# A change to a kernel

A Trainium2 kernel in Tile. Each change is traced through the code before it is run; then its result is given, and at the end why.

## The reference

~~~python
import jax, jax.numpy as jnp
from jax import lax
import numpy as np
D_MODEL = 1024
BATCH = 1
SEQ = 1024
DEPTH = 2
DEC_BATCH = 8
DEC_SEQ = 1
PAST_LEN = 8192
PAGE_SIZE = 128
N_MIXERS = 2
EXPAND = 2
D_INNER = EXPAND * D_MODEL
A_EXPAND_RATIO = 128
A_HEADS = D_MODEL // A_EXPAND_RATIO
A_DK = A_EXPAND_RATIO
A_DV = D_INNER // A_HEADS
A_CHUNK = 64
B_CHUNK = 128
B_GROUPS = 8
B_DG = D_INNER // B_GROUPS
PLE_DIM = 256
N_A = (DEPTH + 1) // 2
N_B = DEPTH // 2
EPS = 1e-6
kernel_name = "hgrn2_chunkmlp_hybrid_step"
def rmsnorm(x, g):
    xf = x.astype(jnp.float32)
    y = xf * lax.rsqrt(jnp.mean(xf * xf, axis=-1, keepdims=True) + EPS)
    return (y * g.astype(jnp.float32)).astype(x.dtype)
def layernorm(x, g, b):
    xf = x.astype(jnp.float32)
    mu = jnp.mean(xf, axis=-1, keepdims=True)
    xc = xf - mu
    y = xc * lax.rsqrt(jnp.mean(xc * xc, axis=-1, keepdims=True) + EPS)
    return (y * g.astype(jnp.float32) + b.astype(jnp.float32)).astype(x.dtype)
def hgrn2_chunkwise(q, k, v, logf, s0):
    B, L = q.shape[0], q.shape[1]
    c = min(A_CHUNK, L)
    n = -(-L // c)
    pad = n * c - L
    def prep(a):
        a = jnp.pad(a.astype(jnp.float32), ((0, 0), (0, pad), (0, 0), (0, 0)))
        return a.reshape(B, n, c, a.shape[2], a.shape[3]).swapaxes(0, 1)
    qc, kc, vc, gc = prep(q), prep(k), prep(v), prep(logf)
    causal = jnp.tril(jnp.ones((c, c), dtype=bool))[None, :, :, None, None]
    def step(S, inp):
        qb, kb, vb, gb = inp
        b = jnp.cumsum(gb, axis=1)
        o_inter = jnp.einsum('bthk,bhkv->bthv', qb * jnp.exp(b), S)
        diff = jnp.where(causal, b[:, :, None] - b[:, None, :], -jnp.inf)
        att = jnp.einsum('bthk,bshk,btshk->btsh', qb, kb, jnp.exp(diff))
        o = o_inter + jnp.einsum('btsh,bshv->bthv', att, vb)
        b_last = b[:, -1]
        k_dec = kb * jnp.exp(b_last[:, None] - b)
        S = jnp.exp(b_last)[..., None] * S + jnp.einsum('bshk,bshv->bhkv', k_dec, vb)
        return S, o
    S, o = lax.scan(step, s0.astype(jnp.float32), (qc, kc, vc, gc))
    o = o.swapaxes(0, 1).reshape(B, n * c, q.shape[2], v.shape[3])[:, :L]
    return o, S
def hgrn2_mixer(h, s0, w_in, lb, g_norm, w_out):
    B, L, _ = h.shape
    proj = h @ w_in
    q, f, i, z = jnp.split(proj, [D_MODEL, 2 * D_MODEL, 2 * D_MODEL + D_INNER], axis=-1)
    q = jax.nn.silu(q).reshape(B, L, A_HEADS, A_DK)
    lbh = lb.astype(jnp.float32).reshape(A_HEADS, A_DK)
    fpre = f.astype(jnp.float32).reshape(B, L, A_HEADS, A_DK)
    logf = jnp.logaddexp(jnp.log(lbh), jnp.log1p(-lbh) + jax.nn.log_sigmoid(fpre))
    k = -jnp.expm1(logf)
    v = i.reshape(B, L, A_HEADS, A_DV)
    o, S = hgrn2_chunkwise(q, k, v, logf, s0)
    o = rmsnorm(o, g_norm).reshape(B, L, D_INNER).astype(h.dtype)
    return (o * jax.nn.silu(z)) @ w_out, S
def chunk_mlp_mixer(h, w_in, ln_g, ln_b, w_sp, b_sp, w_out):
    B, L, _ = h.shape
    proj = h @ w_in
    u, v, z = jnp.split(proj, 3, axis=-1)
    u = jax.nn.gelu(u)
    v = layernorm(jax.nn.gelu(v), ln_g, ln_b)
    c = B_CHUNK
    n = -(-L // c)
    pad = n * c - L
    vc = jnp.pad(v, ((0, 0), (0, pad), (0, 0))).reshape(B, n, c, B_GROUPS, B_DG)
    w = jnp.where(jnp.tril(jnp.ones((c, c), dtype=bool))[None], w_sp, 0.0)
    s = jnp.einsum('gts,bnsgd->bntgd', w, vc) + b_sp.T[None, None, :, :, None]
    s = s.reshape(B, n * c, D_INNER)[:, :L]
    y = (u * s * jax.nn.silu(z)) @ w_out
    v_tail = v[:, ((L - 1) // c) * c:]
    return y, v_tail
def trunk(x, p, s_hgrn, lbs, norm_mix, w_in_a, gnorm_a, w_out_a, w_in_b, ln_v_g, ln_v_b,
          w_spatial, b_spatial, w_out_b, norm_ple, w_ple_gate, w_ple_proj, norm_final):
    h = x
    new_s, new_v = [], []
    for i in range(DEPTH):
        j = i // N_MIXERS
        hn = rmsnorm(h, norm_mix[i])
        if i % N_MIXERS == 0:
            y, S = hgrn2_mixer(hn, s_hgrn[j], w_in_a[j], lbs[j], gnorm_a[j], w_out_a[j])
            new_s.append(S)
        else:
            y, vt = chunk_mlp_mixer(hn, w_in_b[j], ln_v_g[j], ln_v_b[j], w_spatial[j], b_spatial[j], w_out_b[j])
            new_v.append(vt)
        h = h + y
        gate = jax.nn.sigmoid(rmsnorm(h, norm_ple[i]) @ w_ple_gate[i])
        h = h + gate * (p[i] @ w_ple_proj[i])
    return rmsnorm(h, norm_final), jnp.stack(new_s), jnp.stack(new_v)
def setup_inputs(seed: int = 0) -> dict:
    key = jax.random.key(seed)
    ks = jax.random.split(key, 24)
    nrm = jax.random.normal
    f32 = jnp.float32
    return {
        "x_prompt": nrm(ks[0], (BATCH, SEQ, D_MODEL), f32),
        "x_sample": nrm(ks[1], (DEC_BATCH, DEC_SEQ, D_MODEL), f32),
        "state_hgrn": nrm(ks[2], (N_A, DEC_BATCH, A_HEADS, A_DK, A_DV), f32),
        "p_prompt": nrm(ks[3], (DEPTH, BATCH, SEQ, PLE_DIM), f32),
        "p_sample": nrm(ks[4], (DEPTH, DEC_BATCH, DEC_SEQ, PLE_DIM), f32),
        "norm_mix": 1.0 + 0.05 * nrm(ks[5], (DEPTH, D_MODEL), f32),
        "w_in_a": nrm(ks[6], (N_A, D_MODEL, 3 * D_INNER), f32) * D_MODEL ** -0.5,
        "lb_logits": nrm(ks[7], (N_A, A_HEADS * A_DK), f32),
        "gnorm_a": 1.0 + 0.05 * nrm(ks[8], (N_A, A_DV), f32),
        "w_out_a": nrm(ks[9], (N_A, D_INNER, D_MODEL), f32) * D_INNER ** -0.5,
        "w_in_b": nrm(ks[10], (N_B, D_MODEL, 3 * D_INNER), f32) * D_MODEL ** -0.5,
        "ln_v_g": 1.0 + 0.05 * nrm(ks[11], (N_B, D_INNER), f32),
        "ln_v_b": 0.02 * nrm(ks[12], (N_B, D_INNER), f32),
        "w_spatial": nrm(ks[13], (N_B, B_GROUPS, B_CHUNK, B_CHUNK), f32) * B_CHUNK ** -0.5,
        "b_spatial": 1.0 + 0.1 * nrm(ks[14], (N_B, B_GROUPS, B_CHUNK), f32),
        "w_out_b": nrm(ks[15], (N_B, D_INNER, D_MODEL), f32) * D_INNER ** -0.5,
        "norm_ple": 1.0 + 0.05 * nrm(ks[16], (DEPTH, D_MODEL), f32),
        "w_ple_gate": nrm(ks[17], (DEPTH, D_MODEL, D_MODEL), f32) * D_MODEL ** -0.5,
        "w_ple_proj": nrm(ks[18], (DEPTH, PLE_DIM, D_MODEL), f32) * PLE_DIM ** -0.5,
        "norm_final": 1.0 + 0.05 * nrm(ks[19], (D_MODEL,), f32),
    }
def reference(x_prompt, x_sample, state_hgrn, p_prompt, p_sample, norm_mix, w_in_a, lb_logits,
              gnorm_a, w_out_a, w_in_b, ln_v_g, ln_v_b, w_spatial, b_spatial, w_out_b,
              norm_ple, w_ple_gate, w_ple_proj, norm_final):
    lb_cum = jnp.cumsum(jax.nn.softmax(lb_logits.astype(jnp.float32), axis=0), axis=0)
    lbs = lb_cum - lb_cum[0:1]
    s_zero = jnp.zeros((N_A, x_prompt.shape[0], A_HEADS, A_DK, A_DV), jnp.float32)
    y_prompt, state_hgrn_prompt, chunk_v_prompt = trunk(
        x_prompt, p_prompt, s_zero, lbs, norm_mix, w_in_a, gnorm_a, w_out_a, w_in_b, ln_v_g, ln_v_b,
        w_spatial, b_spatial, w_out_b, norm_ple, w_ple_gate, w_ple_proj, norm_final)
    y_sample, state_hgrn_sample, chunk_v_sample = trunk(
        x_sample, p_sample, state_hgrn, lbs, norm_mix, w_in_a, gnorm_a, w_out_a, w_in_b, ln_v_g, ln_v_b,
        w_spatial, b_spatial, w_out_b, norm_ple, w_ple_gate, w_ple_proj, norm_final)
    return (y_prompt, y_sample, state_hgrn_prompt, state_hgrn_sample, chunk_v_prompt, chunk_v_sample)
_drawn_inputs = setup_inputs
def setup_inputs(seed=0):
    import zlib
    import numpy as np
    out = dict(_drawn_inputs(seed))
    spreads = {}
    factors = {'ln_v_b': 2.907, 'norm_ple': 5.219}
    for name, (base, spread) in spreads.items():
        noise = np.random.default_rng([zlib.crc32(name.encode()), seed]).standard_normal(out[name].shape)
        drawn = base * np.exp(spread * noise) if base else spread * noise
        out[name] = __import__('jax').numpy.asarray(drawn.astype(out[name].dtype))
    for name, factor in factors.items():
        out[name] = (out[name] * factor).astype(out[name].dtype)
    return out
~~~

## The kernel

This version passes the check below. Parts that the changes do not touch are left out, as marked.

~~~python
import itertools
from contextlib import ExitStack
import concourse.bass as bass
import concourse.tile as tile
from concourse import mybir
from concourse._compat import with_exitstack
F32 = mybir.dt.float32
F32R = mybir.dt.float32r
I32 = mybir.dt.int32
U8 = mybir.dt.uint8
AF = mybir.ActivationFunctionType
ALU = mybir.AluOpType
PSUM = bass.MemoryType.PSUM
DRAM = bass.MemoryType.DRAM
P = 128
D = 1024
KT = D // P
SEQ = 1024
NS = 8
T = SEQ + NS
DI = 2048
MI = DI // P
NH = 8
DV = 256
PD = 256
EPS = 1e-6
CLAMP = 2.0 ** -26
PRI = 400
NWARM = 12
ZQ = 7
# ... lines 31 to 39 stand in the diff
NT = (3, 3, 2)
CH = (0, 1, 2)
class Ticks:
    def __init__(self):
        self.now = 0
        self.procs = []
    def spawn(self, gen, delay=0):
        self.procs.append([self.now + delay, None, gen])
    def tick(self):
        self.now += 1
        for p in list(self.procs):
            self._run(p)
    def _run(self, p):
        while p in self.procs and self.now >= p[0] and (p[1] is None or p[1]()):
            try:
                y = next(p[2])
            except StopIteration:
                self.procs.remove(p)
# ... lines 58 to 65 left out
def trunk_kernel(ctx, tc, xT, st, pT, nrm, wina, lbl, gna, wouta, winb, lng, lnb, lngr, lnbr,
                 wsp, bsp, woutb, wgate, wproj, cst, msk,
                 yT, so_p, so_s, cv_p, cv_s):
    nc = tc.nc
    V, A, G, PE = nc.vector, nc.scalar, nc.gpsimd, nc.tensor
    ctx.enter_context(tc.manual_schedule(engines={mybir.EngineType.PE}))
    tk = Ticks()
    def pool(stack, name, bufs=1, **kw):
        return stack.enter_context(tc.tile_pool(name=name, bufs=bufs, reuse_waits="tile", **kw))
    cp = pool(ctx, "const")
    dram = ctx.enter_context(tc.tile_pool(name="dram", bufs=1, space=DRAM))
    wp = pool(ctx, "wts", 2)
    pp = pool(ctx, "psum", space=PSUM)
    p2 = [None]
    ident = cp.tile([P, P], F32, name="ident")
    mhalf = cp.tile([P, 8], F32, name="mhalf")
    V.memset(mhalf, -0.5)
    ones = cp.tile([P, P], F32, name="ones")
    g32 = cp.tile([P, 5, KT], F32, name="g32")
    ozd = [dram.tile([P, MI, W[c]], F32, name=f"ozd{c}") for c in CH]
    ppd = [[dram.tile([P, T], F32, name=f"ppd{l}_{m}") for m in range(KT)] for l in range(2)]
    with ExitStack() as s:
# ... lines 88 to 94 left out
        for _ in range(NWARM):
# ... lines 96 to 101 left out
    order += [("Z", 32 + 2 * h) for h in range(1, NH - 1)]
    for h in range(NH):
        order += [("a", 8 + h), ("a", h)] * (h > 0) + [("a", 16 + 2 * h), ("a", 17 + 2 * h)]
    order += [("a", 30 + 2 * NH), ("a", 31 + 2 * NH), ("p", 0, 1)]
# ... lines 106 to 115 left out
    loaded = {}
    ws, nst = [None], [0]
    def split_weights(src, width, names, pl):
        hi = pl.tile([P, width], F32R, name=names[0], **names[2])
        lo = pl.tile([P, width], F32R, name=names[1], **names[2])
        A.copy(hi, src)
        V.tensor_tensor(lo, src, hi.bitcast(F32), ALU.subtract)
        return hi, lo
    PLAIN = ("whi", "wlo", {})
    SUMS = ("shi", "slo", dict(bufs=4))
    staged = {}
    def fetch_weights(n):
        src = wsrc[order[n][0]]
        for i in order[n][1:]:
            src = src[i]
        staged[n] = wp.tile([P, 1024], F32, name="wstg")
        nc.sync.dma_start(staged[n], src)
    def load(n, wait=False):
        if n >= len(order) or n in loaded or wait and order[n][0] == "B":
            return
        if order[n][0][0].isupper():
            loaded[n] = load_unit(*order[n])
            return
        if n not in staged:
            fetch_weights(n)
        stg = staged.pop(n)
        with tc.high_priority(offset=PRI if order[n][:2] == ("p", 1) or order[n][0] in ("b", "g") else 0):
            loaded[n] = split_weights(stg, 1024, PLAIN, wp)
    def load_unit(key, m, f=None):
        a = []
        for _ in range(2):
            third = key != "Z" and nst[0] % 3 == 2
            a.append(ws[0].tile([P, 1024], F32, name="wstg3", bufs=1) if third else
                     wp.tile([P, 1024], F32, name="wstg"))
            nst[0] += key != "Z"
        with tc.high_priority(offset=0 if f is None else PRI):
# ... lines 152 to 154 left out
        w0 = split_weights(a[0], 1024, PLAIN, wp)
        t = ws[0].tile([P, 512], F32, name="ssum", bufs=2)
        eng = G if key == "B" else V
        eng.tensor_tensor(t, a21, a22, ALU.add)
        s1 = split_weights(t, 512, SUMS, ws[0])
        eng.tensor_tensor(t, t, a11, ALU.subtract)
        s2 = split_weights(t, 512, SUMS, ws[0])
        t3 = ws[0].tile([P, 512], F32, name="ssum", bufs=2)
        eng.tensor_tensor(t3, a11, a21, ALU.subtract)
        s3 = split_weights(t3, 512, SUMS, ws[0])
        eng.tensor_tensor(t, a12, t, ALU.subtract)
        s4 = split_weights(t, 512, SUMS, ws[0])
        w1 = split_weights(a[1], 1024, PLAIN, wp)
        return w0, w1, (s1, s2, s3, s4)
    taken = [0]
    def take(*key):
        n = taken[0]
        assert order[n] == key, (order[n], key)
        load(n)
        if order[n:n + 2] == [("p", 0, 1), ("oa", 0, 0)]:
            fetch_weights(n + 1)
        else:
            load(n + 1, key[0] == "b")
        taken[0] += 1
        return loaded[n]
    last, rest = {}, {}
    def split(hi, lo, src, eng=V):
        last["split"] = A.copy(hi, src)
        last["lo"] = eng.tensor_tensor(lo, src, hi.bitcast(F32), ALU.subtract)
    def mm3(ps, wh, wl, xh, xl, first, last, more=False):
        PE.matmul(ps, wh, xh, start=first, stop=False, skip_group_check=more)
        PE.matmul(ps, wh, xl, start=False, stop=False, skip_group_check=more)
        PE.matmul(ps, wl, xh, start=False, stop=last, skip_group_check=more)
    def blk(t, j):
        return t[:, j * P:(j + 1) * P]
    def rsqrt(sp, e, n):
        y = sp.tile([P, n], F32, name=f"rsq{n}", bufs=2)
        G.tensor_tensor(y, e, mhalf[:, :n], ALU.pow)
        return y
    def drain(fill=None, per=0):
        while tk.procs:
# ... lines 196 to 198 left out
                if y is None:
                    break
                n += y
            tk.tick()
    def accum_sq(sp, ssq, src, first, last, w, eng=G, own=False):
        if first:
            A.activation(ssq, src, AF.Square)
            return
        sq = sp.tile([P, 384], F32, name="sql", bufs=1) if last or own else sp.tile([P, 384], F32, name="tmp", bufs=4)
        if last:
            with tc.high_priority(offset=PRI):
                A.activation(sq[:, :w], src, AF.Square)
                if w == W[2]:
                    rest["sq"] = sq
                else:
                    V.tensor_tensor(ssq, ssq, sq[:, :w], ALU.add)
# ... lines 215 to 234 stand in the diff
        for i in range(NT[c] + (c == 2)):
# ... lines 236 to 258 stand in the diff
        ps = pp.tile([P, 512], F32, name="ps_proj", tag="mm", bufs=3)
        for k in range(KT):
            mm3(ps[:, :W[c]], blk(wh, k), blk(wl, k), xh[:, k, :], xl[:, k, :], k == 0, k == KT - 1)
# ... lines 262 to 274 stand in the diff
            A.copy(ph[c], stg)
        V.tensor_tensor(pl[c], stg, ph[c].bitcast(F32), ALU.subtract)
    def places(stg):
        n = [0]
        def place(c, mm):
            pl_, tag, bufs = stg[n[0] % len(stg)]
            n[0] += 1
# ... lines 282 to 288 stand in the diff
                for k in range(2):
# ... lines 290 to 296 stand in the diff
    def load_split(hi, lo, src, stg):
        nc.sync.dma_start(stg, src)
        split(hi, lo, stg)
    def load_zt(zt, parts, stage, n=2, lag=0, tie=True, behind=None):
        todo = [(ozd[c][:, k0 + k:k0 + k + n, :], *(x[:, k:k + n, :] for x in zt[c, k0][:2]), W[c])
                for c, k0 in parts for k in range(0, zt[c, k0][2], n)]
        return load_list(todo, stage, lag, tie, behind)
    def load_list(todo, stage, lag=0, tie=True, behind=None):
        stg = []
        def fetch(i):
            if i < len(todo):
                stg.append(stage(todo[i][3]))
                last["zt"] = nc.sync.dma_start(stg[i], todo[i][0])
        for i in range(len(todo) + lag):
            if not lag:
                fetch(i)
            if i >= lag:
                _, zh, zl, _ = todo[i - lag]
                first = behind and behind()
                with tc.issue_after(first.ins) if first else ExitStack():
                    hi = A.copy(zh, stg[i - lag])
                if tie:
                    tc.keep_in_program_order(hi)
                with tc.issue_after(rest["sum"].ins) if first and "sum" in rest else ExitStack():
                    V.tensor_tensor(zl, stg[i - lag], zh.bitcast(F32), ALU.subtract)
# ... lines 322 to 328 left out
    def run(gen):
        for _ in gen:
            pass
    def out_half(ps, wt, zt, c, hf):
        for k in range(8):
            k0 = max(q for cc, q in zt if cc == c and q <= 8 * hf + k)
            zh, zl = (x[:, 8 * hf + k - k0, :] for x in zt[c, k0][:2])
            mm3(ps[:, :W[c]], blk(wt[0], k), blk(wt[1], k), zh, zl,
                k == 0, k == 7)
            if k % 4 == 3:
                yield 2
    def new_zt():
        return {(c, 0): (hh[c], hl[c], 8) for c in CH}
    def p_in_act(l, stage, load=True):
        fh, fl = (t.rearrange("p k t -> p (k t)")[:, :2 * T].rearrange("p (k t) -> p k t", k=2)
                  for t in (hh[2], hl[2]))
        for c in CH:
            o = slice(OFF[c], OFF[c] + W[c])
# ... lines 347 to 357 stand in the diff
    TS = ("t1", "t2", "t3", "t4")
    tdr = [{n: dram.tile([P, 4, 384], F32, name=f"d{i}{n}") for n in TS} for i in range(4)]
    def store_sums(d, j, rows):
        for n, x in zip(("t1", "t3", "t4", "t2"), rows):
            nc.sync.dma_start(d[n][:, j, :], x)
    def mix_early(todo, tiles, wait=0, between=8):
        for i, (d, j, k) in enumerate(todo):
            t = tiles()
            quarters(k + j, t)
            yield between
            with tc.issue_after(rest["sum"].ins) if "sum" in rest else ExitStack():
                mix_rows(*t)
# ... lines 370 to 375 stand in the diff
        a11, a12, a22 = half(w0, 0), half(w0, 1), half(w1, 1)
        b11, b21, b22, t1, t2, t3, t4, (xh, xl) = (b[x] for x in ("b11", "b21", "b22", "t1", "t2", "t3", "t4", "c2"))
        pre = pre or (lambda m, c: None)
        def bank():
            return pp.tile([P, 512], F32, name="ps_proj", tag="mm", bufs=3)
        def prod(ps, w, x, more=False):
            for k in range(4):
                mm3(ps[:, :384], blk(w[0], k), blk(w[1], k), x[0][:, k, :], x[1][:, k, :], k == 0 and not more,
                    k == 3, more)
            tk.tick()
        def last(m):
            pre(m, 2)
            out(m, 2, proj((w0, w1)[m], xh, xl, 2)[:, :W[2]])
            tk.tick()
        def after(i):
            if i in then:
                then[i]()
        if early:
            last(0)
            if early is True:
                last(1)
                after(0)
        ps1 = bank()
        prod(ps1, a11, b11)
        after(1)
        u2 = up.tile([P, 384], F32, name="u2", bufs=2)
        with tc.high_priority(offset=2 * PRI):
            rest["u2"] = A.copy(u2, ps1[:, :384])
        ps = bank()
        prod(ps, s2, t2)
        with tc.high_priority(offset=PRI):
            rest["sum"] = V.tensor_tensor(u2, ps[:, :384], u2, ALU.add)
        after(2)
        pre(0, 0)
        prod(ps1, a12, b21, True)
        out(0, 0, ps1[:, :384])
        after(3)
        if early is not True:
# ... lines 414 to 427 stand in the diff
        after(5)
        pre(0, 1)
        ps = bank()
        prod(ps, s4, b22)
        with tc.high_priority(offset=PRI):
            rest["sum"] = V.tensor_tensor(u4, ps[:, :384], u4, ALU.add)
        out(0, 1, u4)
        after(6)
        pre(1, 0)
        prod(psd_, a22, t4, True)
        with tc.high_priority(offset=PRI):
            rest["sum"] = V.tensor_tensor(u2, psd_, u2, ALU.add)
        out(1, 0, u2)
        after(7)
        if not early:
            last(1)
    def halves(c, *names):
        return {n: tuple(x[:, 4 * j:4 * j + 4, :] for x in (hh[c], hl[c])) for j, n in enumerate(names)}
    ap = pool(ctx, "act")
    def new_act():
        return ([ap.tile([P, KT, W[c]], F32R, name=f"bh{c}") for c in CH],
                [ap.tile([P, KT, W[c]], F32R, name=f"bl{c}") for c in CH])
    sA = ExitStack()
    hh, hl = new_act()
    fq = pool(sA, "fkq")
    s0 = ExitStack()
    sp = pool(s0, "n0")
    p2[0] = pool(s0, "p2a", space=PSUM)
    sX = ExitStack()
    xp = pool(sX, "xrows", side="right")
    xs = [(sp if c == 2 else xp).tile([P, KT, W[c]], F32, name=f"xs{c}") for c in CH]
    def load_x(c):
# ... lines 460 to 512 stand in the diff
        f = fq.tile([P, 384], F32, name="f", bufs=3)
        qk = fq.tile([P, 2, 384], F32, name="qk", bufs=4)
        k = qk[:, 1, :]
        with tc.high_priority(offset=PRI):
            A.activation(f[:, :w], ps[:, :w], AF.Sigmoid)
            last["read"] = A.activation(k[:, :w], ps[:, :w], AF.Sigmoid, scale=-1.0)
        A.activation(f[:, :w], f[:, :w], AF.Identity, scale=lb[:, 3, h:h + 1], bias=lb[:, 2, h:h + 1])
        A.activation(k[:, :w], k[:, :w], AF.Copy, scale=lb[:, 3, h:h + 1])
        r["f"].append(f)
        r["qk"].append(qk)
        tk.tick()
    def qq(h, r, wt, c, ps=None):
        w = W[c]
        ps = ps or proj(wt, hh[c], hl[c], c)
        sg = fq.tile([P, 384], F32, name="sg", bufs=2)
        with tc.high_priority(offset=PRI):
            last["read"] = A.activation(sg[:, :w], ps[:, :w], AF.Sigmoid)
            V.tensor_tensor(r["qk"][c][:, 0, :w], ps[:, :w], sg[:, :w], ALU.mult)
        tk.tick()
    def new_head():
        return dict(f=[], qk=[], vh=[], vl=[], zs={}, dec={}, oz={})
    for c in CH:
# ... lines 535 to 542 stand in the diff
    for c in CH:
        pf, pq = proj2(wf, wq, c) if c < 2 else (None, None)
        fk(0, r0, wf, c, pf)
        if c == 2:
            take("a", 0)
        qq(0, r0, wq, c, pq)
    assert not tk.procs
    s0.close()
    zd = [[dram.tile([P, 2, W[c]], F32, name=f"zd{h}_{c}") for c in CH] for h in range(NH - 1)]
    gn16 = fq.tile([P, 2], F32, name="gn16")
    nc.sync.dma_start(gn16, gna)
    V.tensor_scalar(gn16, gn16, 16.0, None, ALU.mult)
    def z_gate(out, src, m, w, sg=None):
        sg = sg or fq.tile([P, 384], F32, name="sg", bufs=2)
# ... lines 557 to 589 stand in the diff
    for i in range(2):
        mf = fq.tile([P, 384], F32, name="sg", bufs=2)
        nc.sync.dma_start(mf, msk[:, i, :])
        V.tensor_copy(mask[:, i, :], mf)
    pC = pa.tile([P, 384], F32, name="pC")
    V.memset(pC, 0.0)
    pD = pp.tile([P, 512], F32, name="pD", tag="pA", bufs=1)
    V.memset(pD, 0.0)
    qm = wa.tile([P, NS, 32], F32, name="qm")
    G.memset(qm, 0.0)
    def head_proj(h, r):
        r["t0"] = tk.now
        if h:
            wt = take("a", 8 + h)
            for c in CH:
                fk(h, r, wt, c)
            wt = take("a", h)
            for c in CH:
                qq(h, r, wt, c)
# ... lines 609 to 615 left out
        for m in range(2):
            wt = take("a", 16 + 2 * h + m)
            for c in CH:
                w = W[c]
                ps = proj(wt, hh[c], hl[c], c)
                vf = wa.tile([P, 384], F32, name="vf", bufs=2)
                with tc.high_priority(offset=PRI):
                    last["read"] = A.copy(vf[:, :w], ps[:, :w])
                tk.spawn(v_token_major(h, r, m, c, vf), 3)
                tk.tick()
        if h < NH - 1:
            return
        def zz(wt, m, c):
            if not m:
                r["zs"][c] = wa.tile([P, 2, W[c]], F32, name=f"zs{c}")
            ps = proj(wt, hh[c], hl[c], c)
            with tc.high_priority(offset=PRI):
                z_gate(r["zs"][c][:, m, :], ps[:, :W[c]], m, W[c])
            tk.tick()
            if m == 1:
                r[f"z{c}"] = True
        wz, wz1 = take("a", 32 + 2 * h), take("a", 33 + 2 * h)
        zt.update(new_zt())
        for c in (2, 0, 1):
            zz(wz, 0, c)
# ... lines 641 to 645 left out
    def reload(r, c):
        yield lambda: not any(p[2].__name__ == "mix_more" for p in tk.procs)
        lag = 2 + c
        gen = load_zt(zt, [(c, 0)], (stage2(wa, 2), one(lambda: fq.tile([P, 384], F32, name="f", bufs=3)))[c],
                      2 - c, lag, False, lambda: last["out"] if c else None)
        for _ in range(lag):
            next(gen)
        yield lambda: r.get(f"z{c}")
        for i, _ in enumerate(gen):
            yield 1 if i < 2 or i % 2 or not c else 2
    def v_token_major(h, r, m, c, vf):
        if not m:
            r["vh"].append(wa.tile([P, NT[c], DV], F32R, name=f"vh{c}"))
            r["vl"].append(wa.tile([P, NT[c], DV], F32R, name=f"vl{c}"))
        pt = pp.tile([P, 3, P], F32, name="pt_v", tag="mm", bufs=3)
        for i in range(NT[c]):
# ... lines 662 to 665 left out
        with tc.high_priority(offset=PRI):
            split(r["vh"][c][:, :, m * P:(m + 1) * P], r["vl"][c][:, :, m * P:(m + 1) * P], pt[:, :NT[c], :])
# ... lines 668 to 674 left out
    def at(t, off, *dims):
        return bass.AP(tensor=t.tensor, offset=t.offset + off, ap=[t.ap[0], *([s, n] for s, n in dims)])
    def visit(w, X, Y, q8, k8, kept, q, k):
        todo, busy = [[] for _ in range(4)], [0] * 4
        def job(row, out, kt, qt, n):
            todo[row // 32].append((row, out, kt, qt, n))
# ... lines 681 to 692 left out
        while any(todo):
            g = min((g for g in range(4) if todo[g]), key=lambda g: busy[g])
            row, out, kt, qt, n = todo[g].pop(0)
            PE.matmul(out(slice(row, row + kt.shape[1])), kt, qt, start=True, stop=True)
            busy[g] += max(n, 26)
    def decay(h, r, c):
        w = NT[c] * P
# ... lines 700 to 707 left out
        G.memset(yv[:, :, 3:4], 1.0)
        V.tensor_scalar(two(M, 2, 386), two(f, 3, 1), CLAMP, None, ALU.max)
        V.scalar_tensor_tensor(two(M, 1, 388), two(f, 2, 3), CLAMP, two(M, 2, 386), ALU.max, ALU.mult)
        V.scalar_tensor_tensor(two(M, 0, 390), two(f, 1, 5), CLAMP, two(M, 1, 388), ALU.max, ALU.mult)
        V.scalar_tensor_tensor(xv[:, :, 7:8], v8(f)[:, :, 7:8], CLAMP, xv[:, :, 6:7], ALU.max, ALU.mult)
        V.reciprocal(xv[:, :, 0:4], yv[:, :, 0:4])
        V.reciprocal(yv[:, :, 4:8], xv[:, :, 4:8])
        V.tensor_tensor(X[:, :w], q[:, :w], X[:, :w], ALU.mult)
        V.tensor_tensor(Y[:, :w], k[:, :w], Y[:, :w], ALU.mult)
        yield 8 if h else 4
        V.tensor_tensor(q[:, :w], q[:, :w], f[:, :w], ALU.mult)
        tcur = f[:, :w]
        kept = {}
        for lv in (1, 2, 4, 8, 16, 32, 64):
# ... lines 722 to 725 left out
            if lv == 8:
# ... lines 727 to 729 left out
                with tc.high_priority(offset=PRI):
                    A.copy(k8[:, :w], k[:, :w])
                    A.copy(q8[:, :w // 2].rearrange("p (n l) -> p n l", l=8), at(qk, 8, (16, n), (1, 8)))
            elif lv in (16, 32):
                kept[lv] = wa.tile([P, 2, 192], F32, name=f"qk{lv}", bufs=KB)
                with tc.high_priority(offset=PRI):
                    A.copy(at(kept[lv], 0, (192, 2), (lv, n), (1, lv)), lev)
# ... lines 737 to 742 left out
            with tc.high_priority(offset=PRI if h == NH - 1 else 0):
                V.tensor_tensor(lev, lev, t2.rearrange("p two (n o) -> p two n o", o=1).broadcast_to([P, 2, n, lv]),
                                ALU.mult)
            tn = wa.tile([P, n], F32, name=f"t{2 * lv}", bufs=4 if lv == 64 else 1 if lv < 4 else 2)
            V.tensor_tensor(tn, t2[:, 0], t2[:, 1], ALU.mult)
# ... lines 748 to 750 left out
        split(ah[:, :w], al[:, :w], pC[:, :w])
# ... lines 752 to 761 left out
        with tc.high_priority(offset=PRI):
# ... lines 763 to 768 left out
        with tc.high_priority(offset=PRI):
# ... lines 770 to 774 left out
        with tc.high_priority(offset=PRI):
# ... lines 776 to 782 left out
    def recur(h, r):
        S = Sh = Sl = None
        for c in CH:
# ... lines 786 to 789 left out
            for i in range(NT[c]):
# ... lines 791 to 793 left out
                po = pp.tile([P, DV], F32, name="po", tag="po", bufs=1)
# ... lines 795 to 885 left out
        with tc.high_priority(offset=PRI):
# ... lines 887 to 896 left out
        yield from mix_early([(tdr[1], j, 8) for j in range(2)], head_tiles, 2, 8)
# ... lines 898 to 909 left out
    ph, pl = r["p"]
# ... lines 911 to 932 left out
    for _ in fill:
# ... lines 934 to 939 left out
    def open_rows():
        s = ExitStack()
        hp = pool(s, "h", side="right")
        rows = [[hp.tile([P, W[c]], F32, name=f"h{c}_{m}") for m in range(KT)] for c in CH]
        return s, rows, pool(s, "small", side="right")
    sH, hr, sp = open_rows()
    def new_ssq():
        return [sp.tile([P, W[c]], F32, name=f"ssq{c}", bufs=1) for c in CH]
    def out_phase(key, b, ssq, first, done, pre, begin):
        with ExitStack() as s:
            ws[0] = pool(s, "wsumo")
            up = pool(s, "uo")
            def raw():
                return sp.tile([P, 384], F32, name="raw", tag="tmp", bufs=4)
            def zr(w):
                return up.tile([P, 384], F32, name="zr", bufs=ZR)[:, :w]
# ... lines 956 to 959 left out
            rows = [[hr[c][2 * j + i] for i in range(2) for c in (0, 1)] for j in range(4)]
# ... lines 961 to 974 left out
            def bank():
                return pp.tile([P, 512], F32, name="ps_o", tag="mm", bufs=3)
# ... lines 977 to 989 left out
            def add(m, c, src, end):
                with tc.high_priority(offset=PRI if end and (m >= KT - 2 or m < 2) else 0):
                    V.tensor_tensor(hr[c][m], hr[c][m], src[:, :W[c]], ALU.add)
                if end:
                    sq = lambda: accum_sq(sp, ssq[c], hr[c][m], m == 0, m == KT - 1, W[c], V, True)
# ... lines 995 to 998 left out
            wt = pre["w"] if pre else take(key, 0, 0)
# ... lines 1000 to 1003 left out
            wt = take(key, 1, 0)
            for c in CH:
                add(1, c, plain(pp.tile([P, 384], F32, name="ps_o1", tag=("pA", "po", "pt")[c], bufs=1), wt, c), False)
# ... lines 1007 to 1032 left out
            def units(f, ms, then):
                for m in ms:
                    wt = take(key.capitalize(), m, f)
                    ex, hooks = then.get(m, (None, {}))
# ... lines 1037 to 1071 left out
            for m in range(2):
                wt = take(key, m, 1)
# ... lines 1074 to 1088 left out
    def ple(l, ep, hh, hl, ssq, done, mid=None):
# ... lines 1090 to 1092 left out
            gt = sp.tile([P, 384], F32, name="tmp", bufs=4)
# ... lines 1094 to 1124 left out
    ssq = new_ssq()
# ... lines 1126 to 1144 left out
    def norm_rows(c, ssq, gi, out, d):
        yield d[0]
        with tc.high_priority(offset=PRI):
            rs = norm_sum(sp, ssq[c], c)
        yield d[1]
        pbc = norm_bc(rs, c)
        w = W[c]
        with tc.high_priority(offset=PRI):
# ... lines 1153 to 1158 left out
    def mix():
        for j in range(4):
            b11, b12, b21, b22 = hr[0][j], hr[1][j], hr[0][j + 4], hr[1][j + 4]
# ... lines 1162 to 1169 left out
    with ExitStack() as sG:
# ... lines 1171 to 1173 left out
        with ExitStack() as s:
            pq = pool(s, "p1", side="right")
            ph, pl = [None] * 3, [None] * 3
            def mid():
                behind = last["split"]
# ... lines 1179 to 1184 left out
    hh, hl = hn
# ... lines 1186 to 1195 left out
    def vgroup(m, c, src, d=2):
# ... lines 1197 to 1234 left out
    G.affine_select(wst, wst, [[0, 8], [1, P]], ALU.is_ge, 0.0, base=0, channel_multiplier=-1)
# ... lines 1236 to 1293 left out
    def spatial(g, vn, us, wt, then={}, early=False):
        bts = []
        for mm in range(2):
# ... lines 1297 to 1301 left out
        def pre(mm, c):
            m = 2 * g + mm
            w, nt, n0 = W[c], NT[c], OFF[c] // P
            pss = p2[0].tile([P, 3, P], F32, name="psp", tag="p2", bufs=2)
# ... lines 1306 to 1316 left out
        def out(mm, c, src):
            w, s = W[c], ss[mm, c]
            sg = wb2.tile([P, 384], F32, name="sg", bufs=2)
# ... lines 1320 to 1333 left out
        yield from mix_early([(tdr[3], j, 0) for j in range(4)] + [(tdr[2], j, 8) for j in range(2)], lambda: t)
        yield
    for g in range(8):
# ... lines 1337 to 1354 left out
        else:
            zt = {(0, 0): (hh[0], hl[0], 8), (1, 0): (*xm[1], 4), (1, 4): (*xm[0], 4), (2, 0): (hh[2], hl[2], 8)}
            ph, pl = p_in_act(1, None, False)
# ... lines 1358 to 1366 left out
            def first():
# ... lines 1368 to 1371 left out
    sH, hr, sp = open_rows()
    ssq3 = new_ssq()
    def begin(up, raw, rows, load_h):
        place = itertools.cycle([(up, n, 2, 384) for n in ("u2", "u2", "u4", "u4", "c22", "c22")] + [(ws[0], "ssum", 2, 512)] * 2)
        def to(c, mm):
# ... lines 1377 to 1380 left out
        turns = itertools.cycle([lambda: up.tile([P, 384], F32, name="zr", bufs=ZR)] * ZR + [raw] * 4 +
                                [lambda: sp.tile([P, 384], F32, name="sql", bufs=1)])
        more = load_zt(zt, [(2, 0)], one(lambda: next(turns)()), 1, 8)
        for _ in range(8):
# ... lines 1385 to 1387 left out
        for _ in pple(1, ph, pl, 1, to):
# ... lines 1389 to 1393 left out
    with ExitStack() as sE:
        ep = pool(sE, "end")
        ssq4 = new_ssq()
        def final(c):
            yield FDEL[c][0]
            with tc.high_priority(offset=PRI):
                rs = norm_sum(sp, ssq4[c], c)
            yield FDEL[c][1]
            pbc = norm_bc(rs, c)
            w = W[c]
            if c in GP:
                pbs = sp.tile([P, 384], F32, name="tmp", bufs=4)
# ... lines 1406 to 1419 left out
def kernel(**inputs):
# ... lines 1421 to 1448 left out
    arrays = dict(
        xT=fm(x),
        st=cc(i["state_hgrn"][0].transpose(1, 2, 0, 3)),
        pT=np.stack(pt),
        nrm=cc(nrm.reshape(5, KT, P).transpose(2, 0, 1)),
        wina=wtiles(i["w_in_a"][0]),
        lbl=vec(i["lb_logits"][0]),
# ... lines 1456 to 1467 left out
        cst=np.stack([np.eye(P, dtype=np.float32), np.ones((P, P), np.float32)]),
# ... lines 1469 to 1474 left out
    for n, a in arrays.items():
        feed["in_" + n] = a
        args.append(nc.dram_tensor("in_" + n, a.shape, _mybir.dt.from_np(a.dtype), kind="ExternalInput").ap())
    for n, s in outs.items():
        args.append(nc.dram_tensor("out_" + n, s, _mybir.dt.float32, kind="ExternalOutput").ap())
# ... lines 1480 to 1489 left out
~~~

## The check

Each version is built for the chip and then run in the instruction-level simulator with its race detector on. The run must end, and the outputs must be finite and agree with the reference within bounds. A version can fail by a data race, a semaphore race, a deadlock, NaN or inf, wrong values, a read of memory that it has not written, or a refusal by the build. The simulator fills memory that was never written with NaN and refuses most reads of bytes that still belong to an earlier tile. Tile gives a tile its slot at its first write; tiles of one tag take their slots in the order in which the code first writes them, while other ready work may be reordered; a deadlock over slots is found when the kernel is built.

## Change 1, to the kernel above

~~~diff
--- before.py
+++ after.py
@@ -31,9 +31,10 @@
 ZR = 3
 GP = (0, 2)
 FDEL = ((2, 2), (2, 2), (1, 3))
-SQD = (0, 11, 17)
+SQD = (0, 11, 20)
 KB = 1
-SDEL = ((8, 2), (7, 2), (8, 2))
+SDEL = ((3, 0, 2), (4, 2, 2), (5, 2, 2))
+BEHIND = (0, 1, 3, 4)
 NDEL = (((1, 2), (1, 3), (2, 2)), ((2, 2), (2, 4), (3, 3)))
 OFF = (0, 384, 768)
 W = (384, 384, 264)
@@ -215,20 +216,24 @@
         else:
             A.activation(sq[:, :w], src, AF.Square)
             eng.tensor_tensor(ssq, ssq, sq[:, :w], ALU.add)
-    def norm_sum(sp, ssq, c):
-        cols = NT[c] + (c == 2)
-        pss = pp.tile([P, 512], F32, name="pss", tag="po", bufs=1)
-        parts = ssq if isinstance(ssq, list) else [ssq]
-        if c == 2 and "sq" in rest:
-            parts = parts + [rest.pop("sq")]
-        for i in range(cols):
+    def part_sums(pss, parts, c, first=True, final=True):
+        for i in range(NT[c] + (c == 2)):
             o = min(i * P, W[c] - P)
             for j, t in enumerate(parts):
                 for b in range(0, P, 32):
                     PE.matmul(pss[b:b + 32, i:i + 1], t[:, o + b:o + b + 32], ones[:, 0:1],
-                              start=j == 0, stop=j == len(parts) - 1)
+                              start=first and j == 0 and (final or i == 0), stop=final and j == len(parts) - 1,
+                              skip_group_check=not (first and final))
+    def norm_sum(sp, ssq, c):
+        pss = pp.tile([P, 512], F32, name="pss", tag="po", bufs=1)
+        parts = [ssq]
+        if c == 2 and "sq" in rest:
+            parts = parts + [rest.pop("sq")]
+        part_sums(pss, parts, c)
+        return norm_rs(sp, pss)
+    def norm_rs(sp, pss):
         e = sp.tile([P, 3], F32, name="rms_e", bufs=2)
-        V.tensor_scalar(e, pss[:, :3], D * EPS, None, ALU.add)
+        last["rms"] = V.tensor_scalar(e, pss[:, :3], D * EPS, None, ALU.add)
         return rsqrt(sp, e, 3)
     def norm_bc(y, c):
         pbc = p2[0].tile([P, 512], F32, name="pbc", tag="p2", bufs=2)
@@ -236,23 +241,17 @@
             n = min(P, W[c] - i * P)
             PE.matmul(pbc[:, i * P:i * P + n], y[:, i:i + 1].broadcast_to([P, P]), ident[:, P - n:], start=True, stop=True)
         return pbc
-    def norm_proc(sp, ssq, src, gi, hh, hl, c, d, own=False):
+    def norm_proc(sp, ssq, src, gi, hh, hl, c, d):
         yield d[0]
         with tc.high_priority(offset=PRI):
             rs = norm_sum(sp, ssq, c)
         yield d[1]
         pbc = norm_bc(rs, c)
         w = W[c]
-        lows = []
         for j in range(KT):
-            t = src(j) if own else sp.tile([P, 384], F32, name="tmp", bufs=4)
-            with tc.high_priority(offset=PRI if own else 0):
-                with tc.issue_after(lows[j - 2].ins) if own and j > 1 else ExitStack():
-                    V.scalar_tensor_tensor(t[:, :w], src(j), g32[:, gi, j:j + 1], pbc[:, :w], ALU.mult, ALU.mult)
-                split(hh[:, j, :], hl[:, j, :], t[:, :w], V if j % 2 or own else G)
-            lows.append(last["lo"])
-            if j == 3:
-                last["split4"] = last["split"]
+            t = sp.tile([P, 384], F32, name="tmp", bufs=4)
+            V.scalar_tensor_tensor(t[:, :w], src(j), g32[:, gi, j:j + 1], pbc[:, :w], ALU.mult, ALU.mult)
+            split(hh[:, j, :], hl[:, j, :], t[:, :w], V if j % 2 else G)
     fine = [False]
     def proj(wt, xh, xl, c):
         wh, wl = wt
@@ -262,13 +261,8 @@
             if k in ((1, 3, 5) if fine[0] else (3,)):
                 tk.tick()
         return ps
-    def load_p(ap, l, c, ph, pl, behind=None, to=None, single=False):
+    def load_p(ap, l, c, ph, pl, behind=None, to=None):
         stg = ap.tile([P, 2, W[c]], F32, name=f"pstg{c}", bufs=1)
-        if single:
-            ph[c], pl[c] = [ap.tile([P, 2, W[c]], F32R, name=f"p{x}{c}") for x in "hl"]
-            for k in range(2):
-                load_split(ph[c][:, k], pl[c][:, k], pT[l][:, k, OFF[c]:OFF[c] + W[c]], stg[:, k])
-            return
         nc.sync.dma_start(stg, pT[l][:, :, OFF[c]:OFF[c] + W[c]])
         ph[c], pl[c] = to or [ap.tile([P, 2, W[c]], F32R, name=f"p{x}{c}") for x in "hl"]
         with tc.issue_after(behind.ins) if behind is not None else ExitStack():
@@ -282,7 +276,7 @@
             return pl_.tile([P, 384], F32, name="pple_t", tag=tag, bufs=bufs)[:, :W[c]]
         return place
     def pple(l, ph, pl, half, place):
-        wh, wl = take("p", l, half)
+        wh, wl = take("p", l, half) if l or half else loaded[0]
         for c in CH:
             for mm in range(4):
                 ps = pp.tile([P, 512], F32, name="ps_pple", tag="mm", bufs=3)
@@ -290,7 +284,8 @@
                     b = 2 * mm + k
                     mm3(ps[:, :W[c]], blk(wh, b), blk(wl, b), ph[c][:, k, :], pl[c][:, k, :], k == 0, k == 1)
                 t = place(c, mm)
-                with tc.high_priority(offset=0 if half and not l else PRI):
+                gone = last.pop("gone", None)
+                with tc.high_priority(offset=0 if half and not l else PRI), tc.issue_after(gone.ins) if gone else ExitStack():
                     last["out"] = last["pple"] = A.copy(t, ps[:, :W[c]])
                 nc.sync.dma_start(ppd[l][4 * half + mm][:, OFF[c]:OFF[c] + W[c]], t)
                 yield 1
@@ -347,11 +342,15 @@
             for k in range(2 if load else 0):
                 load_split(fh[:, k, o], fl[:, k, o], pT[l][:, k, o], stage(W[c]))
         return ([fh[:, :, OFF[c]:OFF[c] + W[c]] for c in CH], [fl[:, :, OFF[c]:OFF[c] + W[c]] for c in CH])
-    def mix_rows(b11, b12, b21, b22):
+    def mix_three(b11, b12, b21, b22):
         V.tensor_tensor(b11, b12, b11, ALU.subtract)
         V.tensor_tensor(b12, b22, b12, ALU.subtract)
         V.tensor_tensor(b22, b22, b11, ALU.subtract)
+    def mix_last(b11, b12, b21, b22):
         V.tensor_tensor(b21, b21, b22, ALU.subtract)
+    def mix_rows(*rows):
+        mix_three(*rows)
+        mix_last(*rows)
     def quarters(k, rows):
         for (c, o), t in zip(((0, 0), (1, 0), (0, 4), (1, 4)), rows):
             nc.sync.dma_start(t, ozd[c][:, k + o, :])
@@ -370,6 +369,7 @@
             store_sums(d, j, t)
             if wait or i == 3:
                 yield wait
+    ub = [2]
     def unit(wt, b, up, out, pre=None, early=False, then={}):
         w0, w1, (s1, s2, s3, s4) = wt
         half = lambda w, j: tuple(x[:, j * 512:(j + 1) * 512] for x in w)
@@ -414,14 +414,14 @@
             last(1 if early else 0)
         ps = bank()
         prod(ps, s1, t1)
-        u4 = up.tile([P, 384], F32, name="u4", bufs=2)
+        u4 = up.tile([P, 384], F32, name="u4", bufs=ub[0])
         with tc.high_priority(offset=PRI):
             rest["sum"] = V.tensor_tensor(u4, ps[:, :384], u2, ALU.add)
         after(4)
         pre(1, 1)
         psd_ = pp.tile([P, 384], F32, name="ps_d", tag="pA", bufs=1)
         prod(psd_, s3, t3)
-        c22 = up.tile([P, 384], F32, name="c22", bufs=2)
+        c22 = up.tile([P, 384], F32, name="c22", bufs=ub[0])
         with tc.high_priority(offset=PRI):
             rest["sum"] = V.tensor_tensor(c22, psd_, u4, ALU.add)
         out(1, 1, c22)
@@ -460,53 +460,123 @@
         for j in range(0, KT, 2):
             nc.sync.dma_start(xs[c][:, j:j + 2, :], xT[:, j:j + 2, OFF[c]:OFF[c] + W[c]])
     loaded[0] = [t.rearrange("p k t -> p (k t)")[:, :1024] for t in (hh[2], hl[2])]
+    taken[0] = 1
     w0stg = wp.tile([P, 1024], F32, name="wstg")
     def first_weights(a, b):
         load_split(loaded[0][0][:, a:b], loaded[0][1][:, a:b], wproj[0, 0][:, a:b], w0stg[:, a:b])
+    def first_p(c, n):
+        stg = sp.tile([P, 2, W[c]], F32, name=f"pstg{c}", bufs=1)
+        ph[c], pl[c] = [sp.tile([P, 2, W[c]], F32R, name=f"p{x}{c}") for x in "hl"]
+        for k in range(0, 2, n):
+            load_split(ph[c][:, k:k + n], pl[c][:, k:k + n], pT[0][:, k:k + n, OFF[c]:OFF[c] + W[c]], stg[:, k:k + n])
     ph, pl = [None] * 3, [None] * 3
+    G.memset(ones, 1.0)
+    lb = fq.tile([P, 4, NH], F32, name="lb")
+    first_p(0, 1)
     first_weights(0, 2 * P)
-    load_p(sp, 0, 0, ph, pl, single=True)
-    first_weights(2 * P, 1024)
-    load_p(sp, 0, 1, ph, pl)
+    nc.sync.dma_start(lb[:, 0, :], lbl)
+    gone = sp.tile([P, 8], F32, name="gone")
+    with tc.high_priority(offset=PRI), tc.issue_after(last["split"].ins):
+        G.tensor_tensor(lb[:, 1, :], lb[:, 0, :], lb[:, 0, :], ALU.subtract)
+        ex = A.activation(lb[:, 1, :], lb[:, 1, :], AF.Exp)
+        with tc.issue_after(ex.ins):
+            ex = A.activation(gone, mhalf, AF.Sigmoid)
+    with tc.issue_after(ex.ins):
+        first_weights(2 * P, 4 * P)
+        last["gone"] = last["split"]
+        first_weights(4 * P, 8 * P)
+        first_p(1, 2)
+    low1 = last["lo"]
     load_x(0)
-    nc.sync.dma_start(ones, cst[1])
     nc.sync.dma_start(ident, cst[0])
     nc.sync.dma_start(g32, nrm)
-    lb = fq.tile([P, 4, NH], F32, name="lb")
-    nc.sync.dma_start(lb[:, 0, :], lbl)
-    load_p(sp, 0, 2, ph, pl)
+    stg2 = sp.tile([P, 2, W[2]], F32, name="pstg2", bufs=1)
+    ph[2], pl[2] = [sp.tile([P, 2, W[2]], F32R, name=f"p{x}2") for x in "hl"]
+    nc.sync.dma_start(stg2, pT[0][:, :, OFF[2]:OFF[2] + W[2]])
+    G.tensor_copy(ph[2], stg2)
     fetch_weights(1)
     fetch_weights(2)
     load_x(1)
     load_x(2)
-    V.tensor_scalar(g32, g32, 32.0, None, ALU.mult)
     fill = pple(0, ph, pl, 0, places([(sp, "pple_t", 9)] * 9 + [(fq, "f", 3)] * 3))
+    highs, lows = [[], [], []], [[], [], []]
+    def first_low(n):
+        with tc.high_priority(offset=PRI):
+            last["wlo"] = V.tensor_tensor(loaded[n][1], staged.pop(n), loaded[n][0].bitcast(F32), ALU.subtract)
     def first_norm(c):
+        w = W[c]
         if c:
             yield SQD[c]
-        sq = sp.tile([P, KT, 384], F32, name="sq0", bufs=2)[:, :, :W[c]]
-        for j in range(0, KT, 2):
-            with tc.issue_after(last["pple" if c == 1 else "split"].ins) if c else ExitStack():
+        sq = sp.tile([P, KT, 384], F32, name="sq0", bufs=2)[:, :, :w]
+        def squares(j, behind):
+            with tc.high_priority(offset=PRI), tc.issue_after(behind.ins):
                 A.activation(sq[:, j:j + 2, :], xs[c][:, j:j + 2, :], AF.Square)
-            if not c:
-                V.tensor_tensor(sq[:, j, :], sq[:, j, :], sq[:, j + 1, :], ALU.add)
-        yield from norm_proc(sp, [sq[:, j, :] for j in range(0, KT, 1 if c else 2)], lambda j: xs[c][:, j, :], 0, hh[c], hl[c], c, SDEL[c], True)
-    gone = sp.tile([P, NH], F32, name="gone")
-    V.tensor_tensor(lb[:, 1, :], lb[:, 0, :], lb[:, 0, :], ALU.subtract)
-    A.activation(lb[:, 1, :], lb[:, 1, :], AF.Exp)
+        def added(j, k):
+            return V.tensor_tensor(sq[:, j, :], sq[:, j, :], sq[:, k, :], ALU.add)
+        if c:
+            for j, n in zip(range(0, KT, 2), BEHIND):
+                squares(j, highs[c - 1][n])
+            groups = [sq[:, j, :] for j in range(4)], [sq[:, j, :] for j in range(4, KT)]
+        else:
+            yield 2
+            squares(0, last["pple"])
+            added(0, 1)
+            with tc.issue_after(low1.ins):
+                for j in (2, 3):
+                    V.tensor_tensor(sq[:, j, :], xs[0][:, j, :], xs[0][:, j, :], ALU.mult)
+            added(2, 3)
+            yield 2
+            squares(4, last["pple"])
+            added(0, 2)
+            added(4, 5)
+            yield 1
+            squares(6, last["pple"])
+            with tc.issue_after(added(6, 7).ins):
+                V.tensor_tensor(pl[2], stg2, ph[2].bitcast(F32), ALU.subtract)
+            groups = [sq[:, j, :] for j in (0, 4, 6)], []
+        yield SDEL[c][0]
+        pss = pp.tile([P, 512], F32, name="pss", tag="po", bufs=1)
+        if c:
+            part_sums(pss, groups[0], c, True, False)
+            yield SDEL[c][1]
+        with tc.high_priority(offset=PRI):
+            if c:
+                part_sums(pss, groups[1], c, False, True)
+            else:
+                part_sums(pss, groups[0] + groups[1], c)
+            rs = norm_rs(sp, pss)
+        if not c:
+            with tc.issue_after(last["rms"].ins):
+                V.tensor_scalar(g32, g32, 32.0, None, ALU.mult)
+                first_low(1)
+        yield SDEL[c][2]
+        pbc = norm_bc(rs, c)
+        for j in range(KT):
+            t = xs[c][:, j, :]
+            if j == KT - 2 and c < 2:
+                yield (8, 9)[c]
+            with tc.high_priority(offset=PRI):
+                with tc.issue_after(last["rms"].ins if j == KT - 2 else lows[c][j - 2].ins if j > 1 else last["wlo"].ins):
+                    scaled = V.scalar_tensor_tensor(t, t, g32[:, 0, j:j + 1], pbc[:, :w], ALU.mult, ALU.mult)
+                split(hh[c][:, j, :], hl[c][:, j, :], t)
+                if not c and not j:
+                    with tc.issue_after(scaled.ins):
+                        first_low(2)
+            highs[c].append(last["split"])
+            lows[c].append(last["lo"])
     V.reciprocal(lb[:, 2, :], lb[:, 1, :])
     V.tensor_tensor(lb[:, 1, :], lb[:, 1, :], lb[:, 2, :], ALU.mult)
     V.tensor_tensor(lb[:, 2, :], lb[:, 1, :], lb[:, 1, :], ALU.subtract)
     V.tensor_scalar(lb[:, 3, :], lb[:, 2, :], -1.0, 1.0, ALU.mult, ALU.add)
-    A.activation(gone, lb[:, 3, :], AF.Sigmoid)
     def proj2(w1, w2, c):
-        both = [(wt, pp.tile([P, 512], F32, name="ps_proj", tag="mm", bufs=3)) for wt in (w1, w2)]
+        banks = [pp.tile([P, 512], F32, name="ps_proj", tag="mm", bufs=3) for _ in range(2 - c)]
+        if c:
+            banks.append(pp.tile([P, 384], F32, name="ps_d", tag="pA", bufs=1))
         for k in range(KT):
-            for (wh, wl), ps in both:
+            for (wh, wl), ps in zip((w1, w2), banks):
                 mm3(ps[:, :W[c]], blk(wh, k), blk(wl, k), hh[c][:, k, :], hl[c][:, k, :], k == 0, k == KT - 1)
-            if k < KT - 2:
-                tk.tick()
-        return [ps for _, ps in both]
+            tk.tick()
+        return banks
     def fk(h, r, wt, c, ps=None):
         w = W[c]
         ps = ps or proj(wt, hh[c], hl[c], c)
@@ -535,8 +605,11 @@
         tk.spawn(first_norm(c))
     tk.tick()
     for i, _ in enumerate(fill):
-        if i == 5:
-            load(2)
+        if i == 6:
+            with tc.high_priority(offset=PRI):
+                for n in (1, 2):
+                    loaded[n] = [wp.tile([P, 1024], F32R, name=x) for x in PLAIN[:2]]
+                    A.copy(loaded[n][0], staged[n])
         tk.tick()
     r0 = new_head()
     wf, wq = take("a", 8), loaded[2]
@@ -557,33 +630,49 @@
         last["read"] = A.activation(sg[:, :w], src, AF.Sigmoid)
         V.scalar_tensor_tensor(sg[:, :w] if out is None else out, src, gn16[:, m:m + 1], sg[:, :w], ALU.mult, ALU.mult)
         return sg
-    def z_store(h, m, c, src):
-        sg = z_gate(None, src, m, W[c])
+    def z_store(h, m, c, src, first=0):
+        with tc.high_priority(offset=first):
+            sg = z_gate(None, src, m, W[c])
         nc.sync.dma_start(zd[h][c][:, m, :], sg[:, :W[c]])
     with ExitStack() as sZ:
         zx = pool(sZ, "zforms")
         ws[0] = pool(sZ, "wsumz")
         xz = [tuple(zx.tile([P, 4, 384], F32R, name=f"xz{x}{i}") for x in "hl") for i in range(4)]
         def mix_x():
+            def turn(i, j, t):
+                split(xz[i][0][:, j, :], xz[i][1][:, j, :], t)
+            rows = [[xs[c][:, j + o, :] for c, o in ((0, 0), (1, 0), (0, 4), (1, 4))] for j in range(4)]
             for j in range(4):
-                rows = [xs[c][:, j + o, :] for c, o in ((0, 0), (1, 0), (0, 4), (1, 4))]
-                mix_rows(*rows)
-                for i, t in ((1, rows[3]), (0, rows[0]), (2, rows[1]), (3, rows[2])):
-                    split(xz[i][0][:, j, :], xz[i][1][:, j, :], t)
+                with tc.issue_after(lows[2][-1].ins):
+                    mix_three(*rows[j])
+                turn(1, j, rows[j][3])
                 yield 1
+            yield 2
+            for i, n in ((0, 0), (2, 1)):
+                for j in range(4):
+                    turn(i, j, rows[j][n])
+                    if j % 2:
+                        yield 1
+            for j in range(4):
+                mix_last(*rows[j])
+                turn(3, j, rows[j][2])
+                yield 1
+        up = pool(sZ, "uz")
+        ub[0] = 1
         tk.spawn(mix_x(), 1)
         for m in range(2):
             wz = take("a", 32 + m)
             for c in CH:
-                z_store(0, m, c, proj(wz, hh[c], hl[c], c)[:, :W[c]])
+                z_store(0, m, c, proj(wz, hh[c], hl[c], c)[:, :W[c]], PRI)
                 tk.tick()
-        assert not tk.procs
-        sX.close()
-        up = pool(sZ, "uz", side="right")
         forms = dict(halves(0, "b11", "b21"), b22=halves(1, "b12", "b22")["b22"], c2=(hh[2], hl[2]),
                      **{f"t{i + 1}": x for i, x in enumerate(xz)})
         for h in range(1, NH - 1):
             unit(take("Z", 32 + 2 * h), forms, up, lambda i, c, src: z_store(h, i, c, src), early=int(h == 1))
+            if h == 1:
+                assert not tk.procs
+                sX.close()
+        ub[0] = 2
     wa = pool(sA, "workA")
     pa = pool(sA, "psA", space=PSUM)
     mask = wa.tile([P, 2, 384], U8, name="mask")
~~~

### Trace

1. The hunks, in order.
 - Constants: `SQD`, three-part `SDEL`, and `BEHIND`.
 - `norm_sum` is split into `part_sums` (new start/stop rules on the `po` bank) and `norm_rs`.
 - `norm_proc` loses `own`, and `load_p` loses `single`.
 - `pple` uses `loaded[0]` first and consumes `last["gone"]`.
 - `mix_rows` is split in two, and `ub` sets the bufs of `u4` and `c22`.
 - Prologue: `ones` by memset, an earlier `lb`, an earlier `gone`, `first_p`, and `ph[2]` written by GpSimd.
 - `first_norm` is rewritten, and `proj2` puts one bank on tag `pA` for c=1.
 - Weights 1 and 2 are split by hand at `i == 6`.
 - Z phase: `mix_x` is spread out, `uz` moves to the left side, and `sX` closes after h=1.

2. `part_sums`, whole form (first and final true). `start` is true at j=0 of each column and quadrant. A start clears the bits of bank × quadrant, but earlier columns are complete by then, so nothing is lost.
 Split form, first call: start is true only at i=0, j=0, once for each b in 0, 32, 64, 96. At i=1, j=0 there is no start. The Trainium skill's PSUM page says such a matmul overwrites where the bit is clear, and the i=0 start cleared all of this quadrant's bits in the bank. Column 1 is therefore overwritten, then j=1..3 add. The second call has no start anywhere and adds four more. Its `stop` comes at j=3. The sums are right.

3. Can the single `po` slot interlock? Ticks are counted from 0, taking a yielded number as a delay.
 - c=0 runs at 1, 3, 5, 6, 9 (sums) and 11 (rows 0 to 5). `yield 8` puts rows 6 and 7 at 19.
 - c=1 runs at 1, 12 (squares), 16 and 18 (sums), 20 (rows 0 to 5) and 29 (rows 6, 7).
 - c=2 runs at 1, 21, 26, 28 and 30 (all rows).
 The sums of different c never interleave: 9, then 16–18, then 26–28. No cycle over `po`.

4. Do the Python lists hold what is indexed? `highs[0][4]` is needed at 12; rows 0 to 5 exist from 11. `highs[1][4]` is needed at 21; it exists from 20. `last["pple"]` at tick 3 exists, since tick 2 follows the first fill item. `last["wlo"]` is set at 9 and read at 11.

5. Is `hh` written in program order before `proj2` reads it? Fill has 12 items, so ticks 2 to 13. For c=0, k=0..5 bring 14..19; rows 6 and 7 are traced at 19, before the k=6 matmul. k=6 and 7 give 20 and 21; `fk` and `qq` give 22 and 23. For c=1, k=0..5 give 24..29; rows 6 and 7 come at 29, before k=6. k=6 gives 30, where all of `hh[2]` is written, before `fk` at c=2. Exact, with no slack, but correct. `assert not tk.procs` holds, as c=2 ends at 30.

6. Do the ordering edges form a cycle? Row 6 of c=0 goes behind `last["rms"]`, by then c=1's from tick 18. That needs TensorE sums issued after k=4 of c=0, which reads only rows up to 4, and squares behind `highs[0][4]`. No loop. Row 6 of c=1 waits for c=2's rms at 28, behind k=4 of c=1 and `highs[1][4]`. Same closure. `sq0` has two slots; c=2's waits on c=0's sums at 9. `p2` has two slots; c=2's `pbc` waits on c=0's row 7, which waits only on c=1's rms.

7. Squares for c=0: 0+1, 2+3 (by VectorE), then 0+2, 4+5, 6+7; groups 0, 4, 6 cover eight rows once. For c>0, groups 0–3 and 4–7. `g32` is scaled at 9, before its read at 11, and xs[0] rows 2 and 3 are read before they are scaled in place.

8. Weights. `taken[0] = 1` replaces the skipped `take`; `take("a", 8)` finds `loaded[1]` and `loaded[2]`. The highs are written at `i == 6` (between 7 and 8), the lows at 9 and 11, all before `proj2` at 13. `whi` and `wlo` have two slots each for n=1, 2; `load(3)` comes at `take("a", 0)`, after `wf`'s last matmul. `pl[2]` is written at 6; the first c=2 item of `pple` is traced after tick 9. The `loaded[0]` bytes in `hh[2]` are last read by tick 13 and rewritten at 30.

9. New operands. `G.tensor_copy(ph[2], stg2)` is SBUF to SBUF, so the ban on GpSimd touching PSUM is not met. An F32R output from GpSimd already occurs in `split` with `G`. The low part is taken from the actual high bits, so hi plus lo stays consistent. `gone` reads `mhalf`, memset earlier with 8 columns. `ones` is memset to the value of `cst[1]`. `lb[:,1,:]` is zero, then exp gives 1, as before. `ps_d` on `pA` is a bank of its own, released by the read in `qq`.

10. Z phase: does `mix_x` finish before its tiles are read? From N it runs rows at N+1..N+4, resumes at N+7 and N+8 (xz0), N+9 and N+10 (xz2), and N+11..N+14 (xz3), ending at N+15. The two weight loops give 6 × 2 = 12 ticks, so the unit starts at N+12. `early=1` runs `last(0)`: N+14. The a11 product gives N+15. t2 (xz1, done N+4) is read next, then t1 (N+8), t3 (N+10), and t4 (N+14) last. The assert after the unit holds. The row mapping matches the old one: 0→rows[0], 1→rows[3], 2→rows[1], 3→rows[2]. `mix_last` follows `mix_three`.

11. One slot for `u4` and `c22`: each is last read by its `out` inside its own unit, and the next unit's first write comes later. No cycle.

12. Space in the Z phase, bytes per partition:
 - const 512+32+512+160 = 1216
 - wts 24576
 - act 66048
 - fkq 4608+12288+3072+128+32 = 20128
 - zforms 8×6144 = 49152
 - wsumz 4096+16384 = 20480
 - uz 2×1536+1536+1536 = 6144
 - xrows 24576
 The sum is 212320, against about 208 KiB. It fits with about 500 bytes left; with two bufs for `u4` and `c22` it would not, which accounts for `ub[0] = 1`. Tiles in omitted lines could alter this, but no printed line does.

13. Other callers of `own`, `single` or `last["split4"]` would be in omitted lines; none is printed.

14. No fault was found. The riskiest access is the k=6 read of `hh[0]` in `proj2`, closed by `yield (8, 9)[c]` landing at tick 19 with the `tk.tick()` after k=5. The second risk is the tight space of step 12. The forecast is a pass.

Verdict before the run: it passes the check (chance of passing: 83 in 100).

### Result

The version passed the check.

## Why change 1 passed

A near version gave wrong values:

~~~text
output 0 (1, 1024, 1024): relative error 1.551e-01 (under 2e-2 is asked for); farthest at (0, 488, 242): -0.5882557034492493 for 1.069189190864563
output 1 (8, 1, 1024): relative error 5.611e-07 (under 2e-2 is asked for); farthest at (5, 0, 549): 0.11995329707860947 for 0.11994858831167221
output 2 (1, 1, 8, 128, 256): relative error 4.722e-01 (under 2e-2 is asked for); farthest at (0, 0, 3, 51, 160): 2.6456387042999268 for 0.9053531885147095
output 3 (1, 8, 8, 128, 256): relative error 4.269e-07 (under 2e-2 is asked for); farthest at (0, 3, 1, 115, 8): -1.5773484706878662 for -1.577354073524475
[cut]
~~~

From that version to this one:

~~~diff
--- before.py
+++ after.py
@@ -223,5 +223,6 @@
                 for b in range(0, P, 32):
                     PE.matmul(pss[b:b + 32, i:i + 1], t[:, o + b:o + b + 32], ones[:, 0:1],
-                              start=first and j == 0, stop=final and j == len(parts) - 1, skip_group_check=not (first and final))
+                              start=first and j == 0 and (final or i == 0), stop=final and j == len(parts) - 1,
+                              skip_group_check=not (first and final))
     def norm_sum(sp, ssq, c):
         pss = pp.tile([P, 512], F32, name="pss", tag="po", bufs=1)
~~~

The place most easily broken is the sum of squares for c=1 and c=2, made by two `part_sums` calls into one `pss` bank. The deciding rule is the Trainium skill's PSUM page: a starting matmul clears the written bits of the whole bank in its quadrants, and a later matmul without start overwrites where the bit is clear.

The line is `start=first and j == 0 and (final or i == 0)`. In the first call only column 0 starts, once per 32-partition quadrant. Columns 1 and 2 find clear bits, overwrite, then add. All three columns keep their bits for the second call.

The near version had `start=first and j == 0`. Column 2's start cleared the bits of columns 0 and 1 in the same bank. The second call then replaced their four-row sums by its own first product, so rows 0 to 3 dropped out of the norm.

Its message fits. Token 488 is c=1, offset 104, so column 0; output 0 is off by 1.551e-01 and the prompt state by 4.722e-01. The sample tokens 1024 to 1031 are read from column 2 of c=2 (`ident[:, P - n:]` with n=8), the last one started, and output 1 agrees to 5.611e-07.

On a chip. No chip run of this version is shown, and a pass in the simulator leaves that open.

The trace in hindsight. The forecast was right. Step 2 decided it: it gave the bank-wide clearing and showed that the only start per quadrant is at i=0, before any partial sum exists. One detail of step 6 is false: the edge behind `last["rms"]` is on row 6 (`j == KT - 2`), while row 7 goes behind `lows[c][5]`. Row 6 reads the same `pbc`, so the slot still waits for c=1's rms, and the finding of no cycle stands.

Recounted and confirmed: ticks 9, 16–18 and 26–28 for the sums, 19, 29 and 30 for the last rows, N+14 for t4, and 212320 bytes with about 500 left. Step 14 names the k=6 read in `proj2` as the riskiest access, while the near version broke at the start flag that step 2 had closed.

Step 13 rests on left-out callers, and step 12 leaves room for tiles in left-out lines. The pass settles both for the build and the simulator.

To carry over. When one PSUM accumulation over several columns of a bank is split into two passes, check that no column's start comes after another column of the same bank and quadrant holds a partial sum that is still to be added to.
